# A change to a kernel

A Trainium2 kernel in raw Bass. Each change is traced through the code before it is run; then its result is given, and at the end why.

## The inputs

From the reference program:

~~~python
D_MODEL = 1024
BATCH = 1
SEQ = 256
DEPTH = 1
HEAD_DIM = 64
HEADS_PER_GROUP = 8
ATTN_GROUPS = ((128, 1), (512, 4), (2048, 16))
N_GROUPS = len(ATTN_GROUPS)
N_ATTN_HEADS = N_GROUPS * HEADS_PER_GROUP
ATTN_WIDTH = HEADS_PER_GROUP * HEAD_DIM
QKV_WIDTH = N_GROUPS * 3 * ATTN_WIDTH
BLOCK = 128
POOL_WINDOWS = (2, 4, 8, 16)
POOL_GROUPS = len(POOL_WINDOWS)
POOL_WIDTH = D_MODEL // 2
PGW = POOL_WIDTH // POOL_GROUPS
NUM_BUCKETS = 32
MAX_DISTANCE = 2048
EPS = 1e-6
SPLIT_SIZES = (QKV_WIDTH, ATTN_WIDTH, POOL_WIDTH, POOL_WIDTH, D_MODEL, D_MODEL)
SPLIT_POINTS = (QKV_WIDTH,
                QKV_WIDTH + ATTN_WIDTH,
                QKV_WIDTH + ATTN_WIDTH + POOL_WIDTH,
                QKV_WIDTH + ATTN_WIDTH + 2 * POOL_WIDTH,
                QKV_WIDTH + ATTN_WIDTH + 2 * POOL_WIDTH + D_MODEL)
IN_WIDTH = QKV_WIDTH + ATTN_WIDTH + 2 * POOL_WIDTH + 2 * D_MODEL
DEPTH_2 = 2
GRID_W = 64
CTX_LEN = 256
MIX_HALF = D_MODEL // 2
RET_HEADS = 4
def setup_inputs(seed=0):
    out = dict(first_inputs(seed))
    for name, value in second_inputs(seed + 1).items():
        if name != "x":
            out[name + "_2"] = value
    return out
def setup_inputs(seed=0):
    import zlib
    import numpy as np
    out = dict(_drawn_inputs(seed))
    spreads = {}
    factors = {'norm_g': 3.026,
     'b_ada': 8.0,
     'ev_gla_gk_b_2': 8.0,
     'ev_gla_norm_g_2': 28.425,
     'od_sink_2': 35.451}
    for name, (base, spread) in spreads.items():
        noise = np.random.default_rng([zlib.crc32(name.encode()), seed]).standard_normal(out[name].shape)
        drawn = base * np.exp(spread * noise) if base else spread * noise
        out[name] = __import__('jax').numpy.asarray(drawn.astype(out[name].dtype))
    for name, factor in factors.items():
        out[name] = (out[name] * factor).astype(out[name].dtype)
    return out
~~~

## The kernel

This version passes the check below. Parts that the changes do not touch are left out, as marked.

~~~python
import math
from contextlib import ExitStack
import numpy as np
import concourse.bass as bass
from concourse import mybir
P = 128
D = 1024
KT = D // P
S = 256
NT = S // P
HEADS, HD, GROUPS = 8, 64, 3
DILS = (1, 4, 16)
# ... lines 13 to 15 left out
RH, DK, DV = 4, 64, 128
# ... lines 17 to 91 left out
def build(nc, a, out, cst, at, keep, scratch):
# ... lines 93 to 95 left out
    with ctx:
# ... lines 97 to 118 left out
        stat = sb("stat", [P, 64])
# ... lines 120 to 123 left out
        bank = [ctx.enter_context(nc.psum_tensor(f"bank{i}", [P, 512], f32)) for i in range(8)]
# ... lines 125 to 127 left out
        ident, anti = const("ident"), const("anti")
# ... lines 129 to 179 left out
        T = 2 * S
        B = ExitStack()
# ... lines 182 to 185 left out
        a_hi, a_lo = [sb(n, [P, KT, T], f32r, B) for n in ("a_hi", "a_lo")]
        sb("shift_tr", [P, 16], where=B)
        trB = [sb(f"trB{i}", [P, T], where=B) for i in range(2)]
        with ExitStack() as e:
            gy = sb("gy", [P, 4, D], where=e)
# ... lines 191 to 251 left out
        def add(w, c0, cols, banks, kt=KT, k0=0):
# ... lines 253 to 255 left out
        for c0 in (ATT + 512, ATT + 768, ATT + 1024, ATT + 1280):
            add(w_in, c0, UC, 1)
        for c0 in range(0, ATT + 512, UC):
            add(w_in, c0, UC, 1)
        for c0 in range(ATT + 1536, W_IN, UC):
# ... lines 261 to 264 left out
        for c0 in range(0, D, UC):
            add(a["w_out"][0], c0, UC, 1)
        U_GATES, U_BR, U_POOL = 24, 32, 10
        SUMS_AT = (3, 7, 11, 15, 19, 22)
# ... lines 269 to 275 stand in the diff
            add(a["ev_w_out_2"][0], c0, UC, 2)
        U_M0 = len(units)
        for r in range(4):
# ... lines 279 to 286 left out
        for c0 in range(0, D, UC):
            add(qkv, c0, UC, 1)
        U_OD = len(units)
        for c0 in range(0, D, UC):
# ... lines 291 to 297 left out
        before = [0]
# ... lines 299 to 309 left out
        in_halves(U_EV, 4)
# ... lines 311 to 315 left out
        M0, M0C, M1, M1C = 24, 72, 120, 168
        PRE_Q, EARLY = 16, 3
        vblocks += [(a["w_mod_2"][0], 24 + 4 * n, n, [(1, M0 + 4 * n), (2, M0C + 4 * n)]) for n in range(12)]
# ... lines 319 to 322 left out
            return pre[q % GSP] if q < PRE_Q else graw_a[(q - PRE_Q) % GSA] if q < Q_B else graw_b[q % GSB]
        steps = [(h2, qt) for h2 in range(HEADS // 2) for qt in range(NT)]
        A_BANK = ((2, 3), (4, 5))
# ... lines 326 to 337 stand in the diff
        LOOP_Q, n_ = {}, 0
        for r_ in range(4):
            for j_ in range(8):
# ... lines 341 to 345 left out
        LN_T0 = [24, 32, 40, 48, 56]
        EV_T0 = (8, 16)
        LN_AFF = [0, 2, 4, 6, 0]
# ... lines 349 to 355 stand in the diff
        for t in range(before[-1]):
            i = t % 2 if 24 <= t < 32 else (t - before[U_QKV + 2]) % 2 if before[U_QKV + 2] <= t < before[U_OD] else t % 2 if PAIR0 <= t < PAIR1 and PAIR0 % 2 == 0 else t % 4 if t < PAIR0 else (t - PAIR1) % 4
            slot.append((i, seen[i]))
# ... lines 359 to 363 left out
        def taken(eng, b):
            eng.wait_ge(free[bk(b)], nth(b) + 1)
        def normalised(eng, call, i):
            eng.wait_ge(ln_odd if i % 2 else ln_even, call + 1)
        def all_taken(eng, b):
            for i in range(min(4, b)):
                taken(eng, b - 1 - i)
# ... lines 371 to 378 left out
        vsum, red_done, mod_done = sem("vsum"), sem("red_done"), sem("mod_done")
# ... lines 380 to 390 left out
        rowb, rowb_done = sem("rowb"), sem("rowb_done")
# ... lines 392 to 394 left out
        bc_mm, ex_done, qk_done, kt_mm, kir_done, kv_mm, kv_done, s_mm, sc_done, sp_done, o_mm, ss_done, gy_done = \
            [sem(n) for n in ("bc_mm", "ex_done", "qk_done", "kt_mm", "kir_done", "kv_mm", "kv_done", "s_mm",
                              "sc_done", "sp_done", "o_mm", "ss_done", "gy_done")]
        achain, y_scaled = sem("act_chain"), sem("y_scaled")
        q_wide, k_wide, zeroed = sem("q_wide"), sem("k_wide"), sem("zeroed")
        ey_t, ey_hi, ey_lo = sem("ey_t"), sem("ey_hi"), sem("ey_lo")
# ... lines 401 to 448 left out
        def _(sp_):
# ... lines 450 to 475 left out
            sp_.wait_ge(o_mm, 2 * RH)
# ... lines 477 to 495 left out
        def _(pool):
# ... lines 497 to 500 left out
            pool.memset(stat[:, 40:41], EPS_RMS).then_inc(filled, 1)
            pool.memset(stat[:, 41:42], EPS_LN).then_inc(filled, 1)
# ... lines 503 to 551 left out
            pool.wait_ge(vsum, loop_sums(4 * (len(vblocks) - B_LOOP) - 1))
# ... lines 553 to 564 left out
        def _(pe):
# ... lines 566 to 649 left out
            def gate_rows(cols, banks):
                for i, c in enumerate(cols):
                    for k in range(KT):
                        mm = nc.tensor.matmul(bank[banks[2 * i + k // 4]][:, (k % 4) * P:(k % 4 + 1) * P],
                                              spread(mod[:, c + k:c + k + 1], [[0, P]]), ident, start=True, stop=True)
                mm.then_inc(rowb, 1)
# ... lines 656 to 713 left out
            nc.tensor.transpose(bank[6][:, P:P + NBIAS], brow, ident[0:NBIAS, 0:NBIAS]).then_inc(vec_t, 1)
# ... lines 715 to 751 left out
            for u in range(U_GATES):
                if u < EARLY:
                    unit_part(u, range(4, KT))
                    if u == 0:
                        pe.wait_ge(load_w, 32)
                        pe.wait_ge(filled, FILLS)
                        pe.wait_ge(mod_done, 4)
# ... lines 759 to 774 left out
                if u == U_POOL:
                    pe.wait_ge(load_f, 32)
                    pe.wait_ge(line_done, 3)
                    pe.wait_ge(mod_done, 4 + U_POOL // 4)
# ... lines 779 to 847 left out
            pe.wait_ge(mod_done, 10)
# ... lines 849 to 883 left out
            pe.wait_ge(rowb_done, 1)
# ... lines 885 to 887 left out
            def low_rank(s):
                b = place[U_EV, s]
                wh, wl = [w.rearrange("p (k n) -> p k n", k=KT) for w in split_pair(U_EV, KT * 2 * RANK)]
                pe.wait_ge(lo_done, U_EV + 1)
# ... lines 892 to 922 left out
            def mix_tile(u, i, part=(0, 1)):
                if i == 0 and u > U_EV + 4:
                    gemv_turn(u - U_EV + 5)
                if u in (MIX_QT, MIX_KT):
                    col_unit(u, a_hi, a_lo, T, before[u], (i, i + 1))
                else:
                    row_unit(u, a_hi, a_lo, (2 * i, 2 * i + 1), before[u] + i, part)
                if u < U_EV + 12 and 1 in part:
                    quarters(2)
# ... lines 932 to 940 left out
            def head_scores(hd):
                h = hd % RH
                pe.wait_ge(qk_done, hd + 1)
                if hd:
                    pe.wait_ge(kir_done, hd)
                else:
                    pe.wait_ge(ex_done, 2 * RH)
# ... lines 948 to 950 left out
                if hd:
                    pe.wait_ge(sc_done, hd)
# ... lines 953 to 959 left out
            def head_sums(hd):
                h = hd % RH
                for b in V_TILES.get(hd, ()):
                    taken(pe, b)
                pe.wait_ge(kir_done, hd + 1)
                pe.wait_ge(sc_done, hd + 1)
                for c in range(8):
                    rows = slice(64 * (c % 2), 64 * (c % 2) + 64)
                    mm = nc.tensor.matmul(bank[4 + c % 2][:, (c // 2) * DV:(c // 2 + 1) * DV], kir[rows, c // 2, :],
                                          vv[rows, c // 2, h * DV:(h + 1) * DV], start=True, stop=True)
                mm.then_inc(kv_mm, 1)
            def head_out(hd):
                h = hd % RH
                pe.wait_ge(sc_done, hd + 1)
                pe.wait_ge(sp_done, 2 * (hd + 1))
                if hd:
                    pe.wait_ge(gy_done, hd)
                for i in range(TILES):
                    nc.tensor.matmul(bank[3][:, i * P:(i + 1) * P], sc[hd % 2][:, i, :], vv[:, i, h * DV:(h + 1) * DV],
                                     start=True, stop=False, skip_group_check=True)
                    for half in range(2):
                        c = 2 * i + half
                        mm = nc.tensor.matmul(bank[3][64 * half:64 * half + 64, i * P:(i + 1) * P], qd[:, h, c * CH:(c + 1) * CH],
                                              sp[hd % 2][:, c, :], start=False, stop=True, skip_group_check=True)
                mm.then_inc(o_mm, 1)
            E = U_EV
            mix_tile(E + 4, 0, (0,))
# ... lines 987 to 989 left out
            mix_tile(E + 4, 0, (1,))
            mix_tile(E + 4, 1, (0,))
            decay_sums(2)
            decay_sums(3)
            mix_tile(E + 4, 1, (1,))
            head_scores(0)
# ... lines 996 to 1040 stand in the diff
                wh, wl = [w.rearrange("p (k n) -> p k n", k=KT) for w in split_pair(u)]
                pe.wait_ge(lo_done, u + 1)
                for n in range(2):
                    for k in ks:
                        for i, (w, x) in enumerate(((wh, a_hi), (wh, a_lo), (wl, a_hi))):
                            mm = nc.tensor.matmul(bank[bk(b)][:, n * UC:(n + 1) * UC], x[:, k, n * P:(n + 1) * P], w[:, k, :],
                                                  start=(n == 0 and k == 4 and i == 0), stop=(k == 3 and i == 2),
# ... lines 1048 to 1072 stand in the diff
                pe.wait_ge(y_scaled, 2 + s)
                if s == 0:
                    pe.wait_ge(kv_done, KV_OUT * 2 * RH)
                else:
                    pe.wait_ge(ey_lo, 5)
                for k in range(4):
                    for m in range(2):
                        mm = nc.tensor.transpose(bank[((4, 5), (6, 4))[s][k // 2]][:, (k % 2) * S + m * P:(k % 2) * S + (m + 1) * P],
                                                 gy[:, 2 * s + m, k * P:(k + 1) * P], ident)
                    if k % 2:
                        mm.then_inc(ey_t, 1)
                if s == 0:
                    pe.wait_ge(ey_lo, 6)
                    evo_tile(0, range(4))
            for j in range(1, 4):
                evo_tile(j, range(4))
            pe.wait_ge(ey_lo, 8)
            second_half(U_EVO, 0, a_hi, a_lo, B_LOOP)
# ... lines 1091 to 1140 left out
            def loop_reduce(n):
                pe.wait_ge(vsum, loop_sums(4 * (n - B_LOOP) + 3))
                pe.wait_ge(mod_done, n)
# ... lines 1144 to 1158 left out
            pe.wait_ge(rowb_done, 4)
# ... lines 1160 to 1261 left out
            pe.wait_ge(rowb_done, 6)
# ... lines 1263 to 1281 left out
        def _(act):
            def split_hi(u):
                if u >= len(units):
                    return
                _, kt, cols, _b = units[u]
                act.wait_ge(raw_full[u % LO], 16 * (u // LO + 1))
                if u >= HI:
                    act.wait_ge(tile_done, freed[u - HI])
                nc.scalar.activation(split_pair(u, kt * cols)[0], landing(u, kt * cols), ACT.Copy).then_inc(hi_done, 1)
# ... lines 1291 to 1307 left out
            for m in range(NT):
                nc.scalar.activation(flat(za), xres[:, m, :], ACT.Square, accum_out=stat[:, m:m + 1]).then_inc(sq_sum, 1)
                act.wait_ge(sq_sum, m + 1)
            nc.scalar.activation(stat[:, 2:4], stat[:, 0:2], ACT.Sqrt, bias=stat[:, 40:41], scale=1.0 / D).then_inc(root, 1)
            def gemv_take(n):
                act.wait_ge(gemv_done, 4 * n + 4)
                if n >= 2:
                    act.wait_ge(red_done, n - 1)
                nc.scalar.activation(acc[:, (n % 2) * 256:(n % 2 + 1) * 256], bank[7][:, 0:256],
                                     ACT.Copy).then_inc(gemv_row, 1)
# ... lines 1318 to 1327 left out
            def first_affine(ks):
                for k in ks:
                    if k >= 4:
                        act.wait_ge(tr_lo, k - 3)
                    nc.scalar.activation(tr4[k % 4], X_BANK[k][:, (k % 2) * S:(k % 2 + 1) * S], ACT.Identity,
                                         bias=mod[:, k:k + 1], scale=aff[:, 0, k:k + 1]).then_inc(tr_tmp, 1)
# ... lines 1334 to 1342 left out
            for u in range(U_GATES):
# ... lines 1344 to 1368 left out
                if u == U_POOL:
                    for g in range(2):
                        act.wait_ge(pool_mm, g + 1)
                        nc.scalar.activation(trA[g], bank[4 + g][:, :], ACT.Copy).then_inc(pool_ev, 1)
                    act.wait_ge(mz_tmp, 2)
                    nc.scalar.activation(flat(mz_hi), flat(u_row), ACT.Copy).then_inc(mz_part, 1)
# ... lines 1375 to 1396 left out
            for i in range(2):
                act.wait_ge(za_t, i + 1)
                nc.scalar.activation(flat(at_hi)[:, 512 * i:512 * i + 512], bank[4 + i][:, :], ACT.Copy).then_inc(at_high, 1)
            split_hi(36)
            split_hi(37)
            for i in range(4):
                act.wait_ge(merged, i + 1)
                fs = slice(512 * i, 512 * i + 512)
                nc.scalar.activation(flat(mg_hi)[:, fs], mg_sum[:, fs], ACT.Copy).then_inc(merged_hi, 1)
# ... lines 1406 to 1409 left out
            def affine_rows(t0, c0, scale, shift):
                def high(k):
                    act.wait_ge(tr_tmp, t0 + k + 1)
                    nc.scalar.activation(a_hi[:, k, c0:c0 + S], trh[k % 4], ACT.Copy).then_inc(tr_hi, 1)
                for k in range(KT):
# ... lines 1415 to 1417 left out
                    nc.scalar.activation(trh[k % 4], bank[4 + k // 2][:, (k % 2) * S:(k % 2 + 1) * S], ACT.Identity,
                                         bias=shift(k), scale=scale(k)).then_inc(tr_tmp, 1)
# ... lines 1420 to 1433 left out
            nc.scalar.activation(stat[:, 2:4], stat[:, 0:2], ACT.Sqrt, bias=stat[:, 40:41], scale=1.0 / D).then_inc(root, 1)
# ... lines 1435 to 1440 left out
            def low_rank(s):
                b = place[U_EV, s]
                nc.scalar.activation(lrT[0:2 * RANK, s * S:(s + 1) * S], take(b)[0:2 * RANK, 0:S], ACT.Copy).then_inc(free[bk(b)], 1)
# ... lines 1444 to 1451 left out
            def first_values(s):
                b = place[U_EV + 3, s]
                nc.scalar.activation(vv[:, 2 * s:2 * s + 2, 0:UC], take(b)[:, :].rearrange("p (m n) -> p m n", m=2),
                                     ACT.Copy).then_inc(free[bk(b)], 1)
# ... lines 1456 to 1462 left out
            for i in range(TILES):
# ... lines 1464 to 1466 left out
            for i in range(TILES):
                last = nc.scalar.activation(la[:, i, :], la[:, i, :], ACT.Exp, scale=-1.0)
            act.wait_ge(load_th, 32)
            step(nc.scalar.activation(lgam[:, 4:8], lgam[:, 0:4], ACT.Exp))
            for i in range(TILES):
                nc.scalar.activation(la[:, i, :], la[:, i, :], ACT.Ln, bias=1.0).then_inc(lg_done, 1)
            step(nc.scalar.activation(lgam[:, 4:8], lgam[:, 4:8], ACT.Ln, bias=1.0, scale=-1.0))
            step(nc.scalar.activation(lgam[:, 8:12], lgam[:, 4:8], ACT.Copy, scale=-1.0))
            split_hi(U_EV + 2 + LEAD)
            nc.scalar.activation(stat[:, 61:62], stat[:, 41:42], ACT.Exp)
            first_values(1)
            split_hi(U_EV + 3 + LEAD)
            def take_rows(n):
                act.wait_ge(rowb, n)
                for i, b in enumerate(ROW_BANKS[n]):
                    last = nc.scalar.activation(grow[n][:, i // 2, 512 * (i % 2):512 * (i % 2) + 512], bank[b][:, :], ACT.Copy)
                last.then_inc(rowb_done, 1)
            def mix_take(u, i):
# ... lines 1485 to 1491 stand in the diff
                    nc.scalar.activation(gy[:, 2 * i:2 * i + 2, MIX_G[u]:MIX_G[u] + UC],
                                         take(b)[:, :].rearrange("p (m n) -> p m n", m=2), ACT.Silu).then_inc(free[bk(b)], 1)
                elif u == MIX_QT and i == 0:
                    act.wait_ge(o_mm, 2)
                    spread_queries(take(b), 0).then_inc(free[bk(b)], 1)
                elif u == MIX_QT:
                    nc.scalar.activation(trB[0][:, :], take(b)[:, :], ACT.Copy).then_inc(free[bk(b)], 1)
            def spread_queries(src, n):
                for hh in range(2):
                    for half in range(2):
                        last = nc.scalar.activation(qd[64 * half:64 * half + 64, 2 * n + hh, :], src[64 * hh:64 * hh + 64, :], ACT.Copy)
                return last
            def gla_decays(h):
# ... lines 1505 to 1508 left out
                nc.scalar.activation(ex[0][:, :], b[:, :], ACT.Exp, scale=1.0 / TAU).then_inc(ex_done, 1)
                nc.scalar.activation(ex[1][:, :], b[:, :], ACT.Exp, scale=-1.0 / TAU).then_inc(ex_done, 1)
            def ret_decays():
                act.wait_ge(qk_done, RH)
                for h in range(RH):
                    for i in range(2):
                        nc.scalar.activation(ex[i][:, CH * h:CH * h + CH], const("pos"), ACT.Exp,
                                             scale=lgam[:, 4 + 4 * i + h:5 + 4 * i + h]).then_inc(ex_done, 1)
            def head_rows(hd):
                act.wait_ge(kt_mm, hd + 1)
                if hd:
                    act.wait_ge(kv_mm, hd)
                nc.scalar.activation(flat(kir), bank[6][:, :], ACT.Copy).then_inc(kir_done, 1)
            def head_states(hd):
                act.wait_ge(kv_mm, hd + 1)
                if hd:
                    act.wait_ge(sp_done, 2 * hd)
                else:
                    act.wait_ge(zeroed, 4)
                if hd >= 2:
                    act.wait_ge(o_mm, hd - 1)
                fwd, bwd, both = slice(0, 64), slice(64, P), slice(0, P)
                for rows, c, dst in ((fwd, 0, 1), (bwd, 3, 2), (both, 1, None), (both, 2, None), (fwd, 3, None), (bwd, 0, None),
                                     (fwd, 4, None), (bwd, 7, None), (both, 5, None), (both, 6, None)):
                    to = kv[rows, c, :] if dst is None else sp[hd % 2][rows, dst, :]
                    nc.scalar.activation(to, bank[4 + c % 2][rows, (c // 2) * DV:(c // 2 + 1) * DV], ACT.Copy,
                                         scale=dec[rows, hd % RH, c:c + 1]).then_inc(kv_done, 1)
            def head_squares(hd):
                gla, h = hd < RH, hd % RH
                if hd:
                    act.wait_ge(ss_done, hd)
                act.wait_ge(o_mm, hd + 1)
                col = h + (RH if gla else 0)
                for i in range(TILES):
                    last = nc.scalar.activation(ex[i // 2][:, 256 + (i % 2) * P:256 + (i % 2 + 1) * P], bank[3][:, i * P:(i + 1) * P],
                                                ACT.Square, accum_out=ssq[:, 0, i, col:col + 1])
                last.then_inc(ss_done, 1)
            def head_roots(g):
                cs = slice(4 - 4 * g, 8 - 4 * g)
                act.wait_ge(ss_done, 4 * g + 4)
                nc.scalar.activation(ssq[:, 1, :, cs], ssq[:, 0, :, cs], ACT.Sqrt, bias=stat[:, 40:41], scale=1.0 / DV)\
                    .then_inc(root, 1)
# ... lines 1551 to 1557 stand in the diff
            split_hi(E + 7)
            mix_take(E + 4, 0)
            gla_decays(2)
            gla_decays(3)
            mix_take(E + 4, 1)
            gemv_take(10)
            head_rows(0)
            ret_decays()
            split_hi(E + 8)
            mix_take(E + 5, 0)
            head_states(0)
# ... lines 1569 to 1628 stand in the diff
                for i in range(2):
                    act.wait_ge(ey_t, 5 + 2 * s + i)
                    nc.scalar.activation(a_hi[:, 2 * i:2 * i + 2, s * S:(s + 1) * S],
                                         bank[((4, 5), (6, 4))[s][i]][:, :].rearrange("p (k t) -> p k t", k=2), ACT.Copy).then_inc(ey_hi, 1)
            def norm_part(call, y0, r0):
                act.wait_ge(ln_var, call + 1)
                nc.scalar.activation(bna[:, y0:y0 + 2, 2], bna[:, y0:y0 + 2, 1], ACT.Sqrt, bias=stat[:, 41:42]).then_inc(ln_root, 1)
                act.wait_ge(ln_inv, call + 1)
                nc.scalar.activation(Y[:, y0 + 1, :], R[r0 + 1], ACT.Identity, bias=bna[:, y0 + 1, 4:5],
                                     scale=bna[:, y0 + 1, 3:4]).then_inc(ln_odd, 1)
            def tile_roots(after):
                for m in range(NT):
                    act.wait_ge(ln_var, after + m + 1)
                    nc.scalar.activation(bna[:, m:m + 1, 2], bna[:, m:m + 1, 1], ACT.Sqrt, bias=stat[:, 41:42]).then_inc(ln_root, 1)
# ... lines 1643 to 1646 left out
            def second_half(call, nxt):
                norm_part(call, 0, 0)
                split_hi(nxt)
                split_hi(nxt + 1)
                affine_half(call, 0)
                split_hi(nxt + 2)
                split_hi(nxt + 3)
                norm_part(call + 1, 2, 2)
            def hidden(bt, t, dst, src):
# ... lines 1656 to 1658 left out
                nc.scalar.activation(dst, src, ACT.Copy).then_inc(hid_hi, 1)
# ... lines 1660 to 1678 left out
            def mlp(u0, Tn, mh, hid0, r, lead=8):
# ... lines 1680 to 1683 left out
                for j in range(8):
# ... lines 1685 to 1691 left out
                    for i in range(tn):
# ... lines 1693 to 1696 left out
                        nc.scalar.activation(flat(mh)[:, 512 * t:512 * t + 512], sq_[:, :], ACT.Copy).then_inc(hid_hi, 1)
# ... lines 1698 to 1703 left out
            def take_transposed(n):
                act.wait_ge(kq_t, n + 1)
                src = bank[4 + n if n < KVH else TQ_BANK[n - KVH]][:, :]
                if n < KVH:
                    nc.scalar.activation(k_hi[:, n, :], src, ACT.Copy).then_inc(kq_hi, 1)
# ... lines 1709 to 1715 left out
            def value_rows(s):
                nc.scalar.activation(v_hi[:, 2 * s:2 * s + 2, :], take(place[U_QKV + 1, s])[:, :].rearrange("p (m n) -> p m n", m=2),
                                     ACT.Copy).then_inc(vhi_done, 1)
# ... lines 1719 to 1749 left out
            def window_high(n):
                for e in range(2):
# ... lines 1752 to 1754 left out
                    nc.scalar.activation(pT_hi[:, :, 2 * (n % 2) + e, :], bank[6 + e][:, :].rearrange("p (b q) -> p b q", b=4),
                                         ACT.Copy).then_inc(wa_hi, 1)
# ... lines 1757 to 1785 left out
        def _(dve):
# ... lines 1787 to 1791 left out
            def split_lo(u):
                if u >= len(units):
                    return
                _, kt, cols, _b = units[u]
                n = kt * cols
                dve.wait_ge(hi_done, u + 1)
                nc.vector.tensor_tensor(split_pair(u, n)[1], landing(u, n), bf(whi[u % HI], n), ALU.subtract).then_inc(lo_done, 1)
# ... lines 1799 to 1801 left out
            def take_mod(n):
                dve.wait_ge(red_done, n + 1)
                b0 = vblocks[n][1]
                b, c0 = (7, 256) if n >= 10 else (6, 0)
                for i, (_cv, col) in enumerate(vblocks[n][3]):
                    last = nc.vector.tensor_tensor(mod[:, col:col + 4], bank[b][:, c0 + 4 * i:c0 + 4 * i + 4], biasT[:, b0:b0 + 4], ALU.add)
                last.then_inc(mod_done, 1)
# ... lines 1809 to 1822 left out
            nc.vector.tensor_copy(stat[:, 42:43], stat[:, 40:41]).then_inc(vec_c, 3)
            split_lo(0)
            def first_low(k):
                dve.wait_ge(tr_hi, k + 1)
                nc.vector.tensor_tensor(h_lo[:, k, :], tr4[k % 4], h_hi[:, k, :].bitcast(f32), ALU.subtract).then_inc(tr_lo, 1)
            def first_mod(i, ready):
                dve.wait_ge(red_done, 2 * i + 2)
                ks = slice(4 * i, 4 * i + 4)
                both = [v.rearrange("p (a b) -> p a b", a=2) for v in (mod[:, 0:16], bank[6][:, 256 + 8 * i:264 + 8 * i], biasT[:, 0:16])]
                nc.vector.tensor_tensor(both[0][:, :, ks], both[1], both[2][:, :, ks], ALU.add).then_inc(mod_done, 2)
                dve.wait_ge(mod_done, 2 * i + 2)
# ... lines 1834 to 1846 left out
            for g in range(GROUPS):
                dve.wait_ge(line_mm, g + 1)
                link(nc.vector.tensor_copy(line[:, 0, g, :], LINE_BANK[g][0:HEADS, 0:384]))
                nc.vector.tensor_tensor(line[:, 1, g, :], LINE_BANK[g][0:HEADS, 0:384], line[:, 0, g, :].bitcast(f32),
                                        ALU.subtract).then_inc(line_done, 1)
# ... lines 1852 to 1874 left out
            for u in range(U_GATES):
# ... lines 1876 to 1888 left out
                if u == U_POOL:
# ... lines 1890 to 1899 left out
                    nc.vector.tensor_tensor(flat(mz_lo), flat(u_row), flat(mz_hi).bitcast(f32), ALU.subtract).then_inc(mz_part, 1)
# ... lines 1901 to 1958 left out
            nc.vector.tensor_scalar(aff[:, 2, :], mod[:, M0 + 8:M0 + 16], 1.0, None, ALU.add).then_inc(aff_done, 1)
# ... lines 1960 to 1976 left out
            last.then_inc(rowb_done, 1)
            dve.wait_ge(rowb_done, 1)
            dve.wait_ge(merged_lo, 4)
            def low_rows(t0, c0):
                for k in range(KT):
                    dve.wait_ge(tr_hi, t0 + k + 1)
                    nc.vector.tensor_tensor(a_lo[:, k, c0:c0 + S], trh[k % 4], a_hi[:, k, c0:c0 + S].bitcast(f32),
                                            ALU.subtract).then_inc(tr_lo, 1)
# ... lines 1985 to 2013 left out
            for i in range(TILES):
                dve.wait_ge(lg_done, i + 1)
                nc.vector.scalar_tensor_tensor(out=la[:, i, :], in0=bank[4 + i][:, :], scalar=0.0, in1=la[:, i, :],
                                               op0=ALU.min, op1=ALU.subtract).then_inc(la_done, 1)
# ... lines 2018 to 2032 left out
            def ret_decays(h):
                dve.wait_ge(ex_done, 2 * (RH + h + 1))
                if h < 2:
                    taken(dve, before[MIX_QT])
                    taken(dve, before[MIX_KT])
                else:
                    dve.wait_ge(q_wide, 1)
                    dve.wait_ge(k_wide, 1)
                for t, e in ((qd, ex[0]), (ki, ex[1])):
                    v = t[:, h, :].rearrange("p (c n) -> p c n", c=8)
                    nc.vector.tensor_tensor(v, v, spread(e[:, CH * h:CH * h + CH], [[0, 8], [1, CH]]), ALU.mult)
                nc.vector.tensor_copy(dec[0:64, h, :], spread(ex[0][0:64, CH * h + CH - 1:CH * h + CH], [[0, 8]]))
                nc.vector.tensor_copy(dec[64:P, h, :], spread(ex[0][64:P, CH * h:CH * h + 1], [[0, 8]])).then_inc(qk_done, 1)
            def head_states(hd):
                h, p = hd % RH, sp[hd % 2]
                order = [3, 2, 1, 0, 7, 6, 5, 4]
                for s_ in range(1, 7):
                    dve.wait_ge(kv_done, KV_OUT * hd + (4, 4, 6, 8, 10, 10)[s_ - 1])
                    for rows, c, nx in ((slice(0, 64), s_, s_ + 1), (slice(64, P), order[s_], order[s_ + 1])):
                        if s_ > 1:
                            dve.wait_ge(vchain, chain.at(1 if s_ < 6 else 0))
                        last = nc.vector.scalar_tensor_tensor(out=p[rows, nx, :], in0=p[rows, c, :], scalar=dec[rows, h, c:c + 1],
                                                              in1=kv[rows, c, :], op0=ALU.mult, op1=ALU.add)
                        if s_ < 6:
                            last.then_inc(vchain, 1)
                            chain.up()
                        else:
                            last.then_inc(sp_done, 1)
            def head_scores(hd):
                dve.wait_ge(s_mm, hd + 1)
                if hd >= 2:
                    dve.wait_ge(o_mm, hd - 1)
                s_ = sc[hd % 2]
                nc.vector.tensor_tensor(s_[:, :, :], bank[4][:, :].rearrange("p (i t) -> p i t", i=4),
                                        spread(const("tri_f"), [[0, 4], [1, P]]), ALU.mult)
                link(nc.vector.tensor_tensor(sc2[:, :, :], bank[2][:, :].rearrange("p (i t) -> p i t", i=4),
                                             spread(const("strict_b"), [[0, 4], [1, P]]), ALU.mult))
                nc.vector.tensor_tensor(s_[:, :, :], s_[:, :, :], sc2[:, :, :], ALU.add).then_inc(sc_done, 1)
            def head_gate(hd):
# ... lines 2072 to 2077 stand in the diff
            def unit_scale(g, tiles):
                cs = slice(4 - 4 * g, 8 - 4 * g)
                n = tiles.stop - tiles.start
                g4 = gy[:, tiles, 512 - 512 * g:1024 - 512 * g].rearrange("p i (h n) -> p i h n", h=4)
                nc.vector.tensor_tensor(g4, g4, spread(ssq[:, 2, tiles, cs], [[8, n], [1, 4], [0, DV]]), ALU.mult).then_inc(y_scaled, 1)
            def unit_norm(g):
                cs = slice(4 - 4 * g, 8 - 4 * g)
                dve.wait_ge(root, 3 + g)
                dve.wait_ge(gy_done, 4 * g + 4)
                link(nc.vector.reciprocal(ssq[:, 2, :, cs], ssq[:, 1, :, cs]))
# ... lines 2088 to 2094 stand in the diff
            gla_decays(1)
            split_lo(E + 7)
            gla_decays(2)
            gla_decays(3)
            for i in range(2):
                nc.vector.memset(sp[i][0:64, 0, :], 0.0).then_inc(zeroed, 1)
                nc.vector.memset(sp[i][64:P, 3, :], 0.0).then_inc(zeroed, 1)
            head_scores(0)
# ... lines 2103 to 2159 stand in the diff
            unit_norm(1)
            unit_scale(1, slice(0, 2))
            unit_scale(1, slice(2, 4))
            for s in range(2):
                for i in range(2):
                    dve.wait_ge(ey_hi, 5 + 2 * s + i)
                    cs = slice(s * S, (s + 1) * S)
                    nc.vector.tensor_tensor(a_lo[:, 2 * i:2 * i + 2, cs],
                                            bank[((4, 5), (6, 4))[s][i]][:, :].rearrange("p (k t) -> p k t", k=2),
                                            a_hi[:, 2 * i:2 * i + 2, cs].bitcast(f32), ALU.subtract).then_inc(ey_lo, 1)
# ... lines 2170 to 2180 left out
            def gated_stats(b, g, dst, j, y0, alpha=None):
                cs = slice(j * UC, (j + 1) * UC)
# ... lines 2183 to 2230 left out
            dve.wait_ge(mod_done, B_LOOP)
            affine(0, 0, M0C + 24, M0C + 32)
            affine(1, 0, M0 + 24, M0 + 32).then_inc(aff_done, 1)
            for u in range(U_EVO, U_M0):
                if u == U_EVO:
                    dve.wait_ge(rowb_done, 2)
# ... lines 2237 to 2239 left out
            def hidden(bt, t, ml, mh):
# ... lines 2241 to 2246 left out
                nc.vector.tensor_tensor(ml, src, mh.bitcast(f32), ALU.subtract).then_inc(hid_lo, 1)
# ... lines 2248 to 2294 left out
            def mlp(u0, Tn, mh, ml, hid0, vecs, r, lead=8, js=range(8), stats=False):
# ... lines 2296 to 2300 left out
                for j in js:
# ... lines 2302 to 2306 left out
                    if j == 4:
                        dve.wait_ge(res_done, RES[1] if tn == 2 else RES[3])
                        dve.wait_ge(rowb_done, 4 if tn == 2 else 6)
# ... lines 2310 to 2372 left out
            def low_transposed(n):
                dve.wait_ge(kq_hi, n + 1)
                src = bank[4 + n if n < KVH else TQ_BANK[n - KVH]][:, :]
                if n < KVH:
                    nc.vector.tensor_tensor(k_lo[:, n, :], src, k_hi[:, n, :].bitcast(f32), ALU.subtract).then_inc(kq_ev, 1)
# ... lines 2378 to 2386 left out
            def low_values(s):
                dve.wait_ge(vhi_done, s + 1)
                b = place[U_QKV + 1, s]
                nc.vector.tensor_tensor(v_lo[:, 2 * s:2 * s + 2, :], bank[bk(b)][:, :].rearrange("p (m n) -> p m n", m=2),
                                        v_hi[:, 2 * s:2 * s + 2, :].bitcast(f32), ALU.subtract).then_inc(free[bk(b)], 1)
# ... lines 2392 to 2434 left out
            def window_low(n):
                for e in range(2):
                    dve.wait_ge(wa_hi, 2 * n + e + 1)
                    nc.vector.tensor_tensor(pT_lo[:, :, 2 * (n % 2) + e, :], bank[6 + e][:, :].rearrange("p (b q) -> p b q", b=4),
                                            pT_hi[:, :, 2 * (n % 2) + e, :].bitcast(f32), ALU.subtract).then_inc(wa_lo, 1)
# ... lines 2440 to 2521 left out
~~~

## The check

Each version is built for the chip and then run in the instruction-level simulator with its race detector on. The run must end, and the outputs must be finite and agree with the reference within bounds. A version can fail by a data race, a semaphore race, a deadlock, NaN or inf, wrong values, a read of memory that it has not written, or a refusal by the build. The simulator fills memory that was never written with NaN and refuses most reads of bytes that still belong to an earlier tile. The race detector takes semaphore waits and drains, with what follows from them, as order. Queue order serves between TensorE's matmuls and transposes, except in the row-tile case below; on another engine it does not order a compute instruction's write after an earlier compute instruction's read, whatever the distance. It also counts as data races, when nothing orders them, two engines on one PSUM bank and 32-partition quadrant, reads included; two matmuls from different row tiles of one tiling mode into one bank and quadrant; and two Pool instructions in which different Q7 cores both read or both write the same 16 partitions, the cores being counted from each operand's start partition. A wait on an engine's compute instruction covers its earlier compute instructions. Most reads of SBUF or PSUM bytes last written under another tensor's name are refused, padding included.

## Change 1, to the kernel above

~~~diff
--- before.py
+++ after.py
@@ -269,7 +269,7 @@
         U_EV = len(units)
         ev = a["ev_w_in_2"][0]
         add(ev, EV_IN - 2 * RANK, 2 * RANK, 2)
-        for c0 in (1536, 1792, 2048, 2304, 2560, 2816, 1024, 0, 256, 512, 1280, 768):
+        for c0 in (1536, 1792, 2048, 2304, 2560, 2816, 0, 256, 512, 1024, 768, 1280):
             add(ev, c0, UC, 2)
         U_EVO = len(units)
         for c0 in range(0, D, UC):
@@ -326,12 +326,14 @@
         def rounds(n, e=0, j=0):
             return 6 * (n // 2) + 2 * (n % 2) + e * (n % 2 + 1) + j
         FILLS = 6
-        MIX_V = {U_EV + 4: 256, U_EV + 10: 0, U_EV + 12: 256}
-        MIX_G = {U_EV + 5: 512, U_EV + 6: 768, U_EV + 7: 0, U_EV + 11: 256}
-        MIX_QT, MIX_KT = U_EV + 8, U_EV + 9
+        MIX_V = {U_EV + 4: 256, U_EV + 9: 0, U_EV + 11: 256}
+        MIX_G = {U_EV + 5: 512, U_EV + 6: 768, U_EV + 10: 0, U_EV + 12: 256}
+        MIX_QT, MIX_KT = U_EV + 7, U_EV + 8
         GLA_V0 = (place[U_EV + 3, 0], place[U_EV + 3, 1])
-        V_TILES = {0: GLA_V0, 2: (before[U_EV + 4], before[U_EV + 4] + 1), 4: (before[U_EV + 10], before[U_EV + 10] + 1),
-                   6: (before[U_EV + 12], before[U_EV + 12] + 1)}
+        V_TILES = {0: GLA_V0, 2: (before[U_EV + 4], before[U_EV + 4] + 1), 4: (before[U_EV + 9], before[U_EV + 9] + 1),
+                   6: (before[U_EV + 11], before[U_EV + 11] + 1)}
+        GATE_TILE = {4: before[U_EV + 10] + 1, 6: before[U_EV + 12] + 1}
+        GY_BANK = (7, 0, 7, 0)
         KV_OUT = 10
         U_Q, B_LOOP, LRING = 72, 18, 3
         LOOP_N = [[0, 0, 0, 0, 1, 1, 2, 2], [1, 1, 1, 0, 2, 1, 2, 2], [3, 2, 1, 1, 3, 3, 3, 3], [3, 2, 1, 1, 2, 2, 2, 0]]
@@ -349,7 +351,7 @@
         HID_FIRST = [4, 4, 5, 5, 6, 6, 7, 8]
         res_done, last_half, od_half = sem("res_done"), sem("last_half"), sem("od_half")
         RES = [0, 4, 6, 8, 12]
-        ROW_BANKS = {2: (0, 1), 3: (0, 1), 4: (4, 5, 6, 7), 5: (4, 5), 6: (6, 7)}
+        ROW_BANKS = {2: (6, 1), 3: (7, 2), 4: (4, 5, 6, 7), 5: (4, 5), 6: (6, 7)}
         TILES = 4
         PAIR0, PAIR1 = before[U_EV + 4], before[U_EVO]
         seen, slot = [0] * 4, []
@@ -996,45 +998,48 @@
             mix_tile(E + 5, 0)
             head_sums(0)
             mix_tile(E + 5, 1)
-            mix_tile(E + 6, 0)
             head_out(0)
             head_scores(1)
+            mix_tile(E + 6, 0)
+            head_sums(1)
             mix_tile(E + 6, 1)
-            head_sums(1)
-            mix_tile(E + 7, 0)
-            mix_tile(E + 7, 1)
             head_out(1)
             head_scores(2)
-            mix_tile(E + 8, 0)
+            mix_tile(E + 7, 0)
             head_sums(2)
-            mix_tile(E + 8, 1)
+            mix_tile(E + 7, 1)
             head_out(2)
             head_scores(3)
+            mix_tile(E + 8, 0)
+            head_sums(3)
+            mix_tile(E + 8, 1)
+            head_out(3)
             mix_tile(E + 9, 0)
-            head_sums(3)
+            head_scores(4)
             mix_tile(E + 9, 1)
+            head_sums(4)
             mix_tile(E + 10, 0)
-            head_out(3)
-            mix_tile(E + 10, 1)
-            head_scores(4)
-            mix_tile(E + 11, 0)
-            head_sums(4)
-            mix_tile(E + 11, 1)
             head_out(4)
             head_scores(5)
-            mix_tile(E + 12, 0)
+            mix_tile(E + 10, 1)
             head_sums(5)
-            mix_tile(E + 12, 1)
+            mix_tile(E + 11, 0)
             head_out(5)
+            head_scores(6)
+            mix_tile(E + 11, 1)
             assert gq[0] == U_Q
+            head_sums(6)
             def gy_turn(k):
                 i = k - 4
-                if i < 2:
-                    taken(pe, before[U_EV + 12] + i)
+                if i == 0:
+                    pe.wait_ge(y_scaled, 1)
+                    pe.wait_ge(mod_done, B_LOOP)
+                elif i == 1:
+                    taken(pe, before[U_EV + 12])
                 else:
                     pe.wait_ge(ey_lo, i - 1)
                 for m in range(TILES):
-                    mm = nc.tensor.transpose(bank[i % 2][:, m * P:(m + 1) * P], gy[:, m, k * P:(k + 1) * P], ident)
+                    mm = nc.tensor.transpose(bank[GY_BANK[i]][:, m * P:(m + 1) * P], gy[:, m, k * P:(k + 1) * P], ident)
                 mm.then_inc(ey_t, 1)
             def evo_tile(j, ks):
                 u, b = U_EVO + j, place[U_EVO + j, 0]
@@ -1048,25 +1053,28 @@
                                                   skip_group_check=True)
                 if 3 in ks:
                     mm.then_inc(tile_done, 1)
-            head_scores(6)
-            pe.wait_ge(y_scaled, 1)
+            mix_tile(E + 12, 0)
             gy_turn(4)
+            head_out(6)
+            head_scores(7)
             gy_turn(5)
-            head_sums(6)
+            mix_tile(E + 12, 1)
             gy_turn(6)
             gy_turn(7)
-            head_scores(7)
-            head_out(6)
             head_sums(7)
+            pe.wait_ge(kir_done, 2 * RH)
+            taken(pe, before[U_EV + 12] + 1)
+            gate_rows((M0C + 16,), ROW_BANKS[2])
+            pe.wait_ge(ey_lo, 3)
+            pe.wait_ge(sc_done, 2 * RH)
+            gate_rows((M0 + 16,), ROW_BANKS[3])
             pe.wait_ge(ey_lo, 4)
-            gate_rows((M0C + 16,), ROW_BANKS[2])
+            evo_tile(0, range(4, KT))
+            head_out(7)
+            pe.wait_ge(rowb_done, 2)
+            evo_tile(1, range(4, KT))
+            pe.wait_ge(rowb_done, 3)
             evo_tile(2, range(4, KT))
-            pe.wait_ge(rowb_done, 2)
-            gate_rows((M0 + 16,), ROW_BANKS[3])
-            head_out(7)
-            pe.wait_ge(rowb_done, 3)
-            evo_tile(0, range(4, KT))
-            evo_tile(1, range(4, KT))
             pe.wait_ge(gy_done, 2 * RH)
             evo_tile(3, range(4, KT))
             for s in range(2):
@@ -1485,7 +1493,7 @@
                 b = before[u] + i
                 if u in MIX_V:
                     if u > U_EV + 4:
-                        act.wait_ge(o_mm, 2 if u == U_EV + 10 else 4)
+                        act.wait_ge(o_mm, 2 if u == U_EV + 9 else 4)
                     nc.scalar.activation(vv[:, 2 * i:2 * i + 2, MIX_V[u]:MIX_V[u] + UC],
                                          take(b)[:, :].rearrange("p (m n) -> p m n", m=2), ACT.Copy).then_inc(free[bk(b)], 1)
                 elif u in MIX_G:
@@ -1551,7 +1559,7 @@
             gg = vecT[:, ROWS["gla_g"]:ROWS["gla_g"] + 1]
             def gy_high(i):
                 act.wait_ge(ey_t, i + 1)
-                nc.scalar.activation(a_hi[:, 4 + i, :], bank[i % 2][:, :], ACT.Copy, scale=gg).then_inc(ey_hi, 1)
+                nc.scalar.activation(a_hi[:, 4 + i, :], bank[GY_BANK[i]][:, :], ACT.Copy, scale=gg).then_inc(ey_hi, 1)
             E = U_EV
             gla_decays(0)
             gla_decays(1)
@@ -1569,60 +1577,61 @@
             mix_take(E + 5, 1)
             gemv_take(11)
             split_hi(E + 9)
-            mix_take(E + 6, 0)
             head_squares(0)
             head_rows(1)
+            mix_take(E + 6, 0)
+            head_states(1)
             mix_take(E + 6, 1)
             gemv_take(12)
-            head_states(1)
             split_hi(E + 10)
+            head_squares(1)
+            head_rows(2)
             mix_take(E + 7, 0)
+            head_states(2)
             mix_take(E + 7, 1)
             gemv_take(13)
-            head_squares(1)
-            head_rows(2)
             split_hi(E + 11)
-            mix_take(E + 8, 0)
-            head_states(2)
-            mix_take(E + 8, 1)
-            gemv_take(14)
             head_squares(2)
             head_rows(3)
+            head_states(3)
+            gemv_take(14)
             split_hi(E + 12)
-            head_states(3)
+            head_squares(3)
+            spread_queries(trB[0], 1).then_inc(q_wide, 1)
+            head_roots(0)
+            mix_take(E + 9, 0)
+            head_rows(4)
+            mix_take(E + 9, 1)
             gemv_take(15)
             split_hi(E + 13)
+            head_states(4)
             mix_take(E + 10, 0)
-            head_squares(3)
+            head_squares(4)
+            head_rows(5)
             mix_take(E + 10, 1)
             gemv_take(16)
-            head_rows(4)
-            spread_queries(trB[0], 1).then_inc(q_wide, 1)
+            head_states(5)
             split_hi(E + 14)
             mix_take(E + 11, 0)
-            head_states(4)
+            head_squares(5)
+            head_rows(6)
             mix_take(E + 11, 1)
             gemv_take(17)
-            head_roots(0)
-            head_squares(4)
-            head_rows(5)
+            head_states(6)
             split_hi(E + 15)
             mix_take(E + 12, 0)
-            head_states(5)
+            gy_high(0)
+            head_squares(6)
+            head_rows(7)
+            gy_high(1)
             mix_take(E + 12, 1)
-            split_hi(E + 16)
-            head_squares(5)
-            head_rows(6)
-            gy_high(0)
-            gy_high(1)
-            head_states(6)
             gy_high(2)
             gy_high(3)
-            head_rows(7)
-            head_squares(6)
             head_states(7)
+            nc.scalar.activation(stat[:, 61:62], stat[:, 40:41], ACT.Sqrt)
             take_rows(2)
             take_rows(3)
+            split_hi(E + 16)
             head_squares(7)
             head_roots(1)
             for s in range(2):
@@ -2072,6 +2081,8 @@
                 gla, h = hd < RH, hd % RH
                 dve.wait_ge(o_mm, hd + 1)
                 dve.wait_ge(ss_done, hd + 1)
+                if hd in GATE_TILE:
+                    taken(dve, GATE_TILE[hd])
                 c0 = h * DV + (512 if gla else 0)
                 v = gy[:, :, c0:c0 + DV]
                 nc.vector.tensor_tensor(v, bank[3][:, :].rearrange("p (i t) -> p i t", i=4), v, ALU.mult).then_inc(gy_done, 1)
@@ -2088,7 +2099,7 @@
             gg = vecT[:, ROWS["gla_g"]:ROWS["gla_g"] + 1]
             def gy_low(i):
                 dve.wait_ge(ey_hi, i + 1)
-                nc.vector.scalar_tensor_tensor(out=a_lo[:, 4 + i, :], in0=bank[i % 2][:, :], scalar=gg,
+                nc.vector.scalar_tensor_tensor(out=a_lo[:, 4 + i, :], in0=bank[GY_BANK[i]][:, :], scalar=gg,
                                                in1=a_hi[:, 4 + i, :].bitcast(f32), op0=ALU.mult, op1=ALU.subtract).then_inc(ey_lo, 1)
             E = U_EV
             gla_decays(0)
@@ -2103,57 +2114,57 @@
             split_lo(E + 8)
             take_mod(10)
             head_states(0)
-            split_lo(E + 9)
-            take_mod(11)
             head_gate(0)
             head_scores(1)
+            take_mod(11)
+            split_lo(E + 9)
             head_states(1)
-            split_lo(E + 10)
-            take_mod(12)
             head_gate(1)
             head_scores(2)
-            split_lo(E + 11)
-            take_mod(13)
+            take_mod(12)
+            split_lo(E + 10)
             head_states(2)
             head_gate(2)
             head_scores(3)
-            split_lo(E + 12)
-            take_mod(14)
+            take_mod(13)
+            split_lo(E + 11)
             b = before[MIX_KT]
             dve.wait_ge(s_mm, 2)
             spread_keys(take(b), 0, DK ** -0.5).then_inc(free[bk(b)], 1)
             head_states(3)
             nc.vector.tensor_scalar(trB[1][:, :], take(b + 1)[:, :], DK ** -0.5, None, ALU.mult).then_inc(free[bk(b + 1)], 1)
-            split_lo(E + 13)
-            take_mod(15)
-            for h in range(2):
-                ret_decays(h)
+            ret_decays(0)
             head_gate(3)
+            ret_decays(1)
+            split_lo(E + 12)
+            take_mod(14)
             taken(dve, b + 1)
             dve.wait_ge(s_mm, 4)
             spread_keys(trB[1], 1, 1.0).then_inc(k_wide, 1)
             head_scores(4)
-            split_lo(E + 14)
-            take_mod(16)
-            for h in range(2, RH):
-                ret_decays(h)
+            ret_decays(2)
+            ret_decays(3)
+            take_mod(15)
             head_states(4)
-            head_gate(4)
+            split_lo(E + 13)
             head_scores(5)
             unit_norm(0)
             unit_scale(0, slice(0, 4))
-            split_lo(E + 15)
-            take_mod(17)
+            head_gate(4)
+            take_mod(16)
             head_states(5)
+            split_lo(E + 14)
             head_gate(5)
             head_scores(6)
+            take_mod(17)
+            head_states(6)
             gy_low(0)
+            head_scores(7)
             gy_low(1)
-            head_states(6)
-            head_scores(7)
+            split_lo(E + 15)
+            head_gate(6)
             gy_low(2)
             gy_low(3)
-            head_gate(6)
             head_states(7)
             split_lo(E + 16)
             head_gate(7)
~~~

### Trace

1. The diff, in order.
- Weight columns: units E+7..E+12 (E = `U_EV`) now load 0, 256, 512, 1024, 768, 1280.
- Constants: `MIX_V`, `MIX_G`, `MIX_QT`, `MIX_KT`, `V_TILES` follow; `GATE_TILE` and `GY_BANK = (7, 0, 7, 0)` are new.
- `ROW_BANKS`: 2 becomes (6, 1), 3 becomes (7, 2).
- PE: mix tiles and head steps are reordered; `gy_turn` gets new waits and banks; gate rows and evo tiles move.
- ACT: values wait keyed to E+9; `gy_high` reads `GY_BANK`; order changes; a Sqrt on `stat` is added; `split_hi(E + 16)` moves.
- DVE: `head_gate` waits `GATE_TILE`; `gy_low` reads `GY_BANK`; order changes.

2. Do columns and roles agree? Formerly 0 went with queries, 256 with keys, 512 and 768 with values, 1024 and 1280 with gates. Now E+7 = 0 is `MIX_QT`, E+8 = 256 is `MIX_KT`, E+9 = 512 and E+11 = 768 are values to columns 0 and 256, E+10 = 1024 and E+12 = 1280 are gates to columns 0 and 256. All six agree.

3. Value and gate arrivals. Head 4 sums take both E+9 tiles, head 6 both E+11 tiles. `head_gate(4)` reads `gy[:, :, 0:128]`, and ACT's `head_squares(4)` now precedes `mix_take(E + 10, 1)`, so `ss_done` alone would not cover it. `taken(dve, GATE_TILE[hd])` does; head 6 likewise with E+12 tile 1. Heads 0 and 2 are covered because E+5 and E+6 are taken on ACT before squares(0) and squares(2). Closed.

4. Overwrites of `qd`, `ki`, `dec`. Spreading queries 0 waits `o_mm` 2, and PE issues `head_out(1)` before E+7. Spreading queries 1 now follows `head_squares(3)`, which waits `o_mm` 4; its wait on `ss_done` 3 also covers the earlier ACT write of `trB[0]`. Keys wait `s_mm` 2 and 4. `ret_decays(3)` rewrites `dec[:, 3]` after `taken(dve, b + 1)`, met by a DVE instruction after `head_states(3)`. No unordered access there.

5. Can the new order lock? Around head 4: PE issues `head_out(3)`, E+9 tile 0, `head_scores(4)`, which needs `qk_done` 5 from `ret_decays(0)`, ahead of `head_gate(3)` on DVE. ACT takes E+9 tile 0, `head_rows(4)`, then tile 1, as PE produces them. DVE's `head_gate(4)` waits for E+10 tile 1, issued by PE after `head_scores(5)`, which needs `kir_done` 5 and `sc_done` 5; both exist. At the end, `evo_tile(3)` needs `split_lo(E + 16)`, before `head_gate(7)`, and `split_hi(E + 16)` follows `take_rows(3)`, whose gate rows PE issues earlier. No cycle in the printed waits; the inside of `quarters` and `gemv_turn` is left out.

6. Banks of the new gate rows. Bank 6 was last read by `head_rows(7)`: `kir_done` 8 closes it. Bank 1: `taken(pe, before[U_EV + 12] + 1)`. Bank 7: `gy_low(2)` is covered by `ey_lo` 3. Bank 2: `sc_done` 8. Bank 7 before `gy_turn(4)`: `mod_done` 18 comes from `take_mod(17)`, which is the last read of the vector sums. `gy_turn(5)` uses bank 0 after E+12 tile 0 is taken. Banks close.

7. Where do the transposed gates land? `gy_high(i)` writes `a_hi[:, 4 + i, :]`, all T = 512 columns, and `gy_low(i)` writes `a_lo[:, 4 + i, :]`. Who still reads these? `mix_tile` for a gate unit runs `row_unit(u, a_hi, a_lo, (2 * i, 2 * i + 1), before[u] + i, part)`, over the same `a_hi` and `a_lo`. For i = 1 this is token tiles 2 and 3, columns 256 to 511. The units span KT = 8 chunks of contraction (`add(ev, c0, UC, 2)` with default kt), so chunks 4 and 5 are among the operands.

8. Former order: `mix_tile(E + 12, 1)` came before `gy_turn(4)` on PE. As `ey_t` is raised by a TensorE instruction after it, `ey_t` 1 meant that every mix matmul had read its operands. The Trainium skill's TensorE page says matmuls start and complete in program order, so that wait covered the reads.

9. New order on PE: `mix_tile(E + 12, 0)`, `gy_turn(4)`, `head_out(6)`, `head_scores(7)`, `gy_turn(5)`, `mix_tile(E + 12, 1)`, `gy_turn(6)`. ACT runs `mix_take(E + 12, 0)`, `gy_high(0)`, `head_squares(6)`, `head_rows(7)`, `gy_high(1)`, `mix_take(E + 12, 1)`. Does anything hold `gy_high(0)` until the E+12 tile 1 matmuls? Its only wait is `act.wait_ge(ey_t, i + 1)`, that is `ey_t` 1, reached after `gy_turn(4)`. The same for `gy_high(1)` with `ey_t` 2, reached just before `mix_tile(E + 12, 1)`; it sits on ACT ahead of the take of tile 1.

10. Could the reverse order be enforced? That would be wrong data anyway, and the waits for the tile are bank 1 free of E+11 tile 1 and the weight splits. `gy_turn(5)` waits on `taken(pe, before[U_EV + 12])`, raised before `gy_high(0)`. None of `sp_done` 14, `gy_done` 6 or `kir_done` 7 follows `gy_high(0)` on ACT. So ACT's writes of `a_hi[:, 4:6, 256:512]` and PE's reads of them are unordered. DVE writes `a_lo[:, 4, :]` in `gy_low(0)` after `ey_hi` 1, again without a wait on the tile, and `gy_low(1)` has the same fault. The old normed activations are replaced by gated outputs in a matmul that still needs the former.

11. Remaining places. The added Sqrt writes `stat[:, 61:62]`, last written by ACT long before with many ACT waits between, and reads the filled column 40. Evo tiles 0 to 2 wait for bank release through `ey_lo` 4, `rowb_done` 2 and 3.

12. Forecast: role tables, banks and head waits hold. The fault certain to exist on every schedule is the pair `gy_high(0)`/`mix_tile(E + 12, 1)` on `a_hi`, with its twins on `a_lo`. Values would probably be damaged too, but the race detector should report the unordered write and read first.

Verdict before the run: it fails with a data race (chance of passing: 4 in 100).

### Result

The version failed with a data race.

~~~text
RaceCondition: Single-core race (core 0)
READ(a_hi) without proper synchronization with prior op WRITE(a_hi) which is Activation instruction #364, but this READ is only synchronized with Activation instructions through #363.
Prior Instruction I-11931 : ACT Activation wait:S[ey_t]>=1 out=[dt.float32r@a_hi_set+2048:[[4096, 128], [1, 512]]] in=[dt.float32@bank7_set:[[512, 128], [1, 512]], 0, dt.float32@vecT_set+108:[[109, 128], [1, 1]], 0] func=ActivationFunctionType.Copy  update:S[ey_hi]++1
Current Instruction I-5048 :  PE Matmult out=[dt.float32@bank1_set:[[512, 128], [1, 256]]] in=[dt.float32r@whi0_set+1024:[[2048, 128], [1, 256]], dt.float32r@a_hi_set+2304:[[4096, 128], [1, 128]]] start_tensor_calc=False stop_tensor_calc=False tile_size=(128, 128) tile_position=(0, 0) 
~~~

## Trying a fix

Steps 9 and 10 found it: I-11931 is `gy_high(0)`, writing `a_hi` from 2048 (chunk 4); I-5048, reading at 2304, is `mix_tile(E + 12, 1)` into bank1. The tile must precede `gy_turn(4)`, so `ey_t` covers its reads of `a_hi` and `a_lo`, chunk 5 included.

~~~diff
--- before.py
+++ after.py
@@ -1055,9 +1055,9 @@
                     mm.then_inc(tile_done, 1)
             mix_tile(E + 12, 0)
+            mix_tile(E + 12, 1)
             gy_turn(4)
             head_out(6)
             head_scores(7)
             gy_turn(5)
-            mix_tile(E + 12, 1)
             gy_turn(6)
             gy_turn(7)
~~~

`gy_turn(4)` now follows every mix matmul, so `ey_t` 1 orders ACT's writes and, through `ey_hi`, those of DVE. The moved tile needs bank 1 free of E+11 tile 1, which ACT takes before `mix_take(E + 12, 0)`, so no cycle appears. Its result waits in bank 1, while `gy_turn` uses banks 7 and 0. The remaining risk is a fault that the first race hid, such as a left-out wait on the new gate-row banks. Chance of passing: 77 in 100.

The patched version passed the check.

The run confirms that ordering tile 1 before the early turns removes the reported race, and that the new order ends with values in bounds; the patched version was not run on a chip. The patch cures the fault. It gives up running `gy_turn(4)`, `head_out(6)`, `head_scores(7)` and `gy_turn(5)` ahead of tile 1. "must precede" is too strong: by the printed lines, `gy_high(0)` and `gy_high(1)` placed after `mix_take(E + 12, 1)` on ACT would serve too; that order was not run.

## Why change 1 failed

A write by one engine over an operand that another engine still has to read must be ordered after that read, here by a wait on a semaphore that the reading engine raises after it. The rule comes from the message and from the Trainium skill, whose architecture page calls unsynced access a real hazard. Before the change the TensorE order protected these lines: the last mix tile stood ahead of the first turn, so `ey_t` followed its reads. A chip could be harmed: tile 1 could multiply already replaced activations (not run).

The trace in hindsight. The forecast was right. Steps 7 to 10 decided it and hold: the full 512-column write, the half read afterwards, and the lack of a wait between them. The message confirms the pair on `a_hi`. The `a_lo` twins named in step 10 are real by the code but were not reported; the patched version orders them as well, since `gy_low` follows `ey_hi`, which follows `ey_t`. Steps 7 and 10 rested partly on the left-out body of `row_unit`; the printed offsets and the output bank support that reading. Step 5 left `quarters` and `gemv_turn` open; the pass of the patched version shows no deadlock in its order, which differs from the traced one only in where tile 1 of E+12 stands.

To carry over. When a change moves a step that overwrites a shared buffer, or the signal that releases that step, ahead of a reader of the old contents, compare the bytes written with the bytes still to be read, and find the wait that puts the write after those reads.
